# A change to a kernel

A Trainium2 kernel in Tile. Each change is traced through the code before it is run; then its result is given, and at the end why.

## The inputs

From the reference program:

~~~python
D_MODEL = 1024
BATCH = 1
SEQ = 1024
DEPTH = 1
HEAD_DIM = 64
DIL_PAIRS = ((128, 1), (512, 4), (2048, 16))
N_DIL_GROUPS = len(DIL_PAIRS)
HEADS_PER_DIL_GROUP = 4
N_DIL_HEADS = N_DIL_GROUPS * HEADS_PER_DIL_GROUP
DIL_WIDTH = N_DIL_HEADS * HEAD_DIM
DIL_OUT_WIDTH = HEADS_PER_DIL_GROUP * HEAD_DIM
N_FOX_HEADS = 8
FOX_WIDTH = N_FOX_HEADS * HEAD_DIM
FOX_BLOCK = 128
N_BRANCHES = 2
D_FF = -(-8 * D_MODEL // (3 * 256)) * 256
RMS_EPS = 1e-6
NEG_INF = -1e30
ATTN_SCALE = HEAD_DIM ** -0.5
IN_COLS = 3 * DIL_WIDTH + 3 * FOX_WIDTH + N_FOX_HEADS + N_BRANCHES * D_MODEL
kernel_name = 'hybrid_dilated_fox_gated_block'
_drawn_inputs = setup_inputs
def setup_inputs(seed: int = 0) -> dict:
    key = jax.random.key(seed)
    ks = jax.random.split(key, 13)
    f32 = jnp.float32
    def dense(k, shape, fan_in, gain=1.0):
        return jax.random.normal(k, shape, f32) * (gain * fan_in ** -0.5)
    return {
        'x': jax.random.normal(ks[0], (BATCH, SEQ, D_MODEL), f32),
        'norm_mix_g': 1.0 + 0.01 * jax.random.normal(ks[1], (DEPTH, D_MODEL), f32),
        'w_in': dense(ks[2], (DEPTH, D_MODEL, IN_COLS), D_MODEL),
        'b_fgt': jax.random.uniform(ks[3], (DEPTH, N_FOX_HEADS), f32, 1.0, 4.0),
        'b_gate': 0.01 * jax.random.normal(ks[4], (DEPTH, N_BRANCHES * D_MODEL), f32),
        'w_dil_out': dense(ks[5], (DEPTH, DIL_OUT_WIDTH, D_MODEL), DIL_OUT_WIDTH),
        'w_fox_out': dense(ks[6], (DEPTH, FOX_WIDTH, D_MODEL), FOX_WIDTH),
        'w_out': dense(ks[7], (DEPTH, D_MODEL, D_MODEL), D_MODEL),
        'norm_ffn_g': 1.0 + 0.01 * jax.random.normal(ks[8], (DEPTH, D_MODEL), f32),
        'w_ffn_in': dense(ks[9], (DEPTH, D_MODEL, 2 * D_FF), D_MODEL),
        'w_ffn_down': dense(ks[10], (DEPTH, D_FF, D_MODEL), D_FF),
        'norm_final_g': 1.0 + 0.01 * jax.random.normal(ks[11], (D_MODEL,), f32),
    }
def setup_inputs(seed=0):
    import zlib
    import numpy as np
    out = dict(_drawn_inputs(seed))
    spreads = {}
    factors = {'norm_mix_g': 8.0, 'b_gate': 30.178, 'norm_ffn_g': 34.111, 'norm_final_g': 31.996}
    for name, (base, spread) in spreads.items():
        noise = np.random.default_rng([zlib.crc32(name.encode()), seed]).standard_normal(out[name].shape)
        drawn = base * np.exp(spread * noise) if base else spread * noise
        out[name] = __import__('jax').numpy.asarray(drawn.astype(out[name].dtype))
    for name, factor in factors.items():
        out[name] = (out[name] * factor).astype(out[name].dtype)
    return out
~~~

## The kernel

This version passes the check below. Parts that the changes do not touch are left out, as marked.

~~~python
from contextlib import ExitStack
import concourse.bass as bass
import concourse.tile as tile
from concourse import bass_isa, mybir
from concourse.masks import make_identity
from concourse._compat import with_exitstack
F32 = mybir.dt.float32
F32R = mybir.dt.float32r
I32 = mybir.dt.int32
AF = mybir.ActivationFunctionType
ALU = mybir.AluOpType
PSUM = bass.MemoryType.PSUM
P = 128
D = 1024
S = 1024
KT = D // P
NT = S // P
HALF = 512
DH = 64
SCALE = DH ** -0.5
EPS = 1e-6
DIL_W = 768
FOX_W = 512
FOX0 = 3 * DIL_W
# ... lines 25 to 28 left out
NEG = -1e30
BIG = 1e33
SLOPES = [2.0 ** (-8.0 * k / 12.0) for k in range(1, 13)]
class Pair:
    def __init__(self, hi, lo):
        self.hi, self.lo = hi, lo
    def __getitem__(self, idx):
        return Pair(self.hi[idx], self.lo[idx])
# ... lines 37 to 53 left out
):
# ... lines 55 to 57 left out
    def pool_of(name, bufs, side="left"):
        return tc.tile_pool(name=name, bufs=bufs, side=side, reuse_waits="tile")
    wpool = ctx.enter_context(tc.tile_pool(name="wpool", bufs=2))
    cpool = ctx.enter_context(tc.tile_pool(name="cpool", bufs=1))
    small = ctx.enter_context(tc.tile_pool(name="small", bufs=4))
    right = ctx.enter_context(tc.tile_pool(name="right", bufs=1, side="right")).tile([P, 88], F32, name="right")
# ... lines 64 to 68 left out
    dpool = ctx.enter_context(tc.tile_pool(name="dpool", bufs=1, space=bass.MemoryType.DRAM))
    o_dram = dpool.tile([6, P, S], F32, name="o_dram")
    uid = [0]
    def nm(s):
        uid[0] += 1
        return f"{s}_{uid[0]}"
    def pd():
        return psd.tile([P, HALF], F32, tag="d", name=nm("pd"))
    def split(hi, lo, src):
        nc.scalar.activation(out=hi, in_=src, func=AF.Copy)
        return nc.vector.tensor_tensor(out=lo, in0=src, in1=hi.bitcast(F32), op=ALU.subtract)
    def mm3(psum, w, m, start, stop):
        nc.tensor.matmul(psum, w.hi, m.hi, start=start, stop=False)
        nc.tensor.matmul(psum, w.hi, m.lo, start=False, stop=False)
        last_mm[0] = nc.tensor.matmul(psum, w.lo, m.hi, start=False, stop=stop)
    last_mm = [None]
    last_w = [None]
    def load_w(src, kt, n, tag="w", bufs=2, pool=None, chunk=None, rpool=None, rbufs=2, shared=0, between=None):
        pool = pool or wpool
        row = -(-n // P) * P
        hi = pool.tile([P, kt, row], F32R, tag=tag + "h", name=nm("wh"), bufs=bufs)
        lo = pool.tile([P, kt, row], F32R, tag=tag + "l", name=nm("wl"), bufs=bufs)
        chunk = chunk or n
        for c0 in range(0, n, chunk):
            cs = slice(c0, min(n, c0 + chunk))
            own = rpool and c0 >= shared
            raw = (rpool if own else wpool).tile([P, kt, cs.stop - c0], F32, tag="wr", name=nm("wr"),
                                                 bufs=rbufs if own else 2)
# ... lines 97 to 104 left out
    ones = cpool.tile([P, P], F32, name="ones")
# ... lines 106 to 130 left out
    def norm_transpose(xt, gain, hT, col, pool, by_sqrt, bufs=2):
# ... lines 132 to 137 left out
        for k0 in range(0, KT, 4):
# ... lines 139 to 162 left out
    hT_all = Pair(hT_t[:, 0], hT_t[:, 1])
    hT = [hT_all[:, :, hh * HALF:(hh + 1) * HALF] for hh in range(2)]
    g_dram = dpool.tile([2 * KT, P, S], F32, name="g_dram")
    fqk_dram = dpool.tile([2, 4, 2, P, S], F32, name="fqk_dram")
    vf_dram = dpool.tile([NT, P, FOX_W], F32, name="vf_dram")
    dqk_dram = dpool.tile([2, 3, 2, P, S], F32, name="dqk_dram")
    vd_dram = dpool.tile([3, NT, P, 256], F32, name="vd_dram")
    STR = ((1, 4, 8), (1, 8, 8))
# ... lines 171 to 175 left out
    def ahead(pool, c0, dst, dl=1, sc=1.0):
# ... lines 177 to 182 left out
        for hh in range(2):
            st = pool.tile([P, dl, n], F32, tag="fst", name=nm("fst"), bufs=2)
            nc.scalar.activation(out=st[:], in_=view(pf[hh][:], dl), func=AF.Copy, scale=sc)
            nc.scalar.dma_start(out=residues(dst, dl, hh), in_=st[:])
    def dil_cols(u, g, a):
        return a * DIL_W + g * 256 + u * P
    TWOS = [[(0, g, a) for g in range(2)] for a in range(2)] + [[(0, 2, a), (1, 0, a)] for a in range(2)]
    TWOS.append([(1, g, 0) for g in (1, 2)])
    BESIDE = [(1, g, 1) for g in (1, 2)]
    B11, B21 = hT[0][:, :4], hT[0][:, 4:]
    B12, B22 = hT[1][:, :4], hT[1][:, 4:]
    def raw_w(src):
        t = wpool.tile([P, KT, P], F32, tag="wr", name=nm("wr"), bufs=2)
# ... lines 196 to 201 left out
    def left_side(pool, rg, ru, bufs):
        def pair(k, tag, bufs):
            return Pair(*[pool.tile([P, k, P], F32R, tag=tag + n, name=nm("w" + n), bufs=bufs) for n in "hl"])
        def fill(w, raw):
# ... lines 206 to 223 left out
    def projections(pool, T, c, dst, dls, sc, hl=False):
        T1, T2, T3, T4 = T
        def put(i, hh, op):
            st = pool.tile([P, dls[i], HALF // dls[i]], F32, tag="qo", name=nm("qo"), bufs=4)
            op(st[:], dls[i])
            if hl:
                flat = st[:].rearrange("p r i -> p (r i)")
                hi = pool.tile([P, HALF], F32R, tag="qh", name=nm("qh"), bufs=2)
                split(hi[:], flat, flat)
                d = dst[i][:, :, hh * HALF:(hh + 1) * HALF]
                nc.scalar.dma_start(out=d[0], in_=hi[:].bitcast(F32))
                nc.gpsimd.dma_start(out=d[1], in_=flat)
            else:
                nc.gpsimd.dma_start(out=residues(dst[i], dls[i], hh), in_=st[:])
        cc, v2, v3 = [pool.tile([P, HALF], F32, tag=n, name=nm(n), bufs=1) for n in ("cc", "v2", "v3")]
        A1, S12, S34, A22 = left_side(pool, *[raw_w(w_in[:, c0:c0 + P]) for c0 in c], 1)
        b1, b2, b3 = pd(), pd(), pd()
        def copy(out, bank, r=1):
            nc.scalar.activation(out=out, in_=view(bank[:], r), func=AF.Copy, scale=sc)
        def join(out, bank, other, r=1):
            p, q = view(bank[:], r), view(other[:], r)
            if sc == 1.0:
                nc.vector.tensor_tensor(out=out, in0=p, in1=q, op=ALU.add)
            else:
                nc.vector.scalar_tensor_tensor(out=out, in0=p, scalar=sc, in1=q, op0=ALU.mult, op1=ALU.add)
        flat = view(cc[:], 1), view(v2[:], 1), view(v3[:], 1)
        prod(b1, A1[:, :4], B11, True)
        copy(flat[0], b1)
        prod(b2, S12[:, 4:], T2, True)
        join(flat[1], b2, cc)
        prod(b1, A1[:, 4:], B21)
        put(0, 0, lambda o, r: copy(o, b1, r))
        prod(b2, S34[:, :4], T3)
        join(flat[2], b2, cc)
        prod(b3, S12[:, :4], T1, True)
        put(1, 1, lambda o, r: join(o, b3, v3, r))
        prod(b2, A22, T4)
        put(1, 0, lambda o, r: join(o, b2, cc, r))
        prod(b3, S34[:, 4:], B22)
        put(0, 1, lambda o, r: join(o, b3, v2, r))
# ... lines 264 to 267 left out
    half = [slice(0, 64), slice(64, 128)]
    def finish(pool, po, den, o):
        dn = pool.tile([P, HALF], F32, tag="den", name=nm("den"), bufs=1)
# ... lines 271 to 273 left out
        nc.vector.tensor_tensor(out=dn[:], in0=den[:], in1=rn[:], op=ALU.mult)
        nc.vector.scalar_tensor_tensor(out=dn[:], in0=dn[:], scalar=2.0, in1=rn[:],
                                       op0=ALU.subtract, op1=ALU.mult)
        nc.vector.scalar_tensor_tensor(out=o, in0=po[:], scalar=-1.0, in1=dn[:],
                                       op0=ALU.mult, op1=ALU.mult)
    def turns(ops):
        done = []
        for two in zip(*ops[::-1]):
            for o, a, b in two:
# ... lines 283 to 286 left out
                else:
                    with tc.issue_after(done[0].ins), tc.issue_after(done[1].ins):
                        mm()
    lf = cpool.tile([P, NT, 8], F32, name="lf")
    negc = cpool.tile([P, NT, 8], F32, name="negc")
    w0_ctx = pool_of("w0", 1, side="right")
    w0pool = w0_ctx.__enter__()
    def load_wv(w, cols):
        for c0, n, at in cols:
            raw = wpool.tile([P, KT, n], F32, tag="wr" if n == P else "wf", name=nm("wr"), bufs=2 if n == P else 1)
            nc.sync.dma_start(out=raw[:], in_=w_in[:, c0:c0 + n].rearrange("(k p) c -> p k c", p=P))
            last = split(w.hi[:, :, at:at + n], w.lo[:, :, at:at + n], raw[:])
        return last
    with pool_of("foxv", 2) as vpool:
        xts = []
        def load_x():
            i = len(xts)
            if i < NT:
                xts.append(vpool.tile([P, D], F32, tag="xt", name=nm("xt"), bufs=4))
                nc.sync.dma_start(out=xts[i][:], in_=x[i * P:(i + 1) * P, :])
        load_x()
        gain1 = load_gain(vpool, norm_mix_g)
        nc.gpsimd.memset(ones[:], 1.0)
        bg = cpool.tile([P, 16], F32, name="bg")
        bf = cpool.tile([P, 8], F32, name="bf")
        nc.gpsimd.dma_start(out=bf[0:1, :], in_=b_fgt[0:1, :])
        with nc.allow_non_contiguous_dma("per-partition gate bias"):
            nc.gpsimd.dma_start(out=bg[:], in_=b_gate[0].rearrange("(k p) -> p k", p=P))
        nc.gpsimd.partition_broadcast(bf[:], bf[0:1, :])
        wv = load_w(w_in[:, FOX0 + 2 * FOX_W:FGT0], KT, FOX_W, tag="wv", bufs=1, pool=vpool,
                    chunk=P, rpool=vpool, rbufs=3, shared=2 * P, between=load_x)
        def values(i):
            hh, c = divmod(i * P, HALF)
            st = vpool.tile([P, FOX_W], F32, tag="vst", name=nm("vst"), bufs=2)
            n = 256 if i < 2 else FOX_W
            for c0 in range(0, FOX_W, n):
                pv = pd()
                for k in range(KT):
                    mm3(pv[:, :n], hT[hh][:, k, c:c + P], wv[:, k, c0:c0 + n], k == 0, k == KT - 1)
                nc.vector.tensor_copy(st[:, c0:c0 + n], pv[:, :n])
            nc.gpsimd.dma_start(out=vf_dram[i], in_=st[:])
        for i in range(NT):
            load_x()
            hh, c = divmod(i * P, HALF)
            norm_transpose(xts[i][:], gain1, hT[hh], c, vpool, False)
            if i == NT - 3:
                w0 = Pair(*[w0pool.tile([P, KT, 264], F32R, name=nm("w0"), bufs=1) for _ in range(2)])
                load_wv(w0, [(2 * DIL_W, 128, 0), (2 * DIL_W + 128, 128, 128), (FGT0, 8, 256)])
# ... lines 335 to 479 stand in the diff
                pt = pd()
                kj = kx[e][:, j * P:(j + 1) * P]
                nc.tensor.matmul(pt[:, HALF - n:], kj, qx[e][:, qs], start=True, stop=False)
                nc.tensor.matmul(pt[:, HALF - n:], kj, ql[e][:, qs], start=False, stop=True)
                Lj = L[:, off[j]:off[j + 1]]
                c0 = HALF - width[j]
                nc.scalar.activation(out=Lj, in_=pt[:, c0:], func=AF.Identity,
                                     bias=negc[:, j, h:h + 1])
                if j >= 4 * b:
                    nc.gpsimd.affine_select(out=Lj[:, :P], in_=Lj[:, :P], compare_op=ALU.is_ge,
                                            fill=NEG, base=0, pattern=[[1, P]], channel_multiplier=-1)
                if j == 0:
                    if b == 0:
                        nc.vector.tensor_copy(Mx[:, :P], Lj[:, :P])
# ... lines 494 to 500 stand in the diff
            nj = 4 * b + 4
            runs = [(j, j + 2) for j in range(0, 4 * b, 2)] + [(j, j + 1) for j in range(4 * b, nj)]
            for j0, j1 in runs:
                Lr = L[:, off[j0]:off[j1]]
                n = j1 - j0
                c0 = HALF - width[j0]
                if n == 1:
                    nc.vector.tensor_tensor(out=Lr, in0=Lr, in1=Mx[:, c0:], op=ALU.subtract)
# ... lines 509 to 515 stand in the diff
                c0 = HALF - width[j]
                if j == 1 and c0:
                    nc.vector.tensor_copy(Mx[:, :c0], L[:, :c0])
                prev = L[:, c0:HALF] if j == 1 else Mx[:, c0:]
                nc.vector.tensor_tensor(out=Mx[:, c0:], in0=prev, in1=L[:, off[j]:off[j + 1]], op=ALU.add)
        def fox_values(pool, scs, pr, b):
            nj = 4 * b + 4
            for sc in scs:
                fox_exp(sc, b)
            po, den = pd(), pd()
# ... lines 526 to 550 stand in the diff
        for u, g, a in BESIDE:
            ahead(fpool, dil_cols(u, g, a), dqk_dram[u, g, a], STR[a][g], (SCALE, 1.0)[a])
        vd, last_pv = [None, None, None], [None]
# ... lines 554 to 570 stand in the diff
                pts = [pd(), pd()]
                ms = [P if j < NT - 1 else 64 for j in range(4 * jj, 4 * jj + 4)]
                turns([[(pts[e][:, i * P:i * P + m], rows(0, 1, e)[:, 0, j * P:(j + 1) * P],
                         rows(0, 0, e)[:, 0, j * P + b:j * P + 2 * m:2])
                        for i, (j, m) in enumerate(zip(range(4 * jj, NT), ms))] for e in range(2)])
                for e in range(2):
                    for a, m, w in ((0, 4, P),) if jj == 0 else ((0, 3, P), (3, 1, 64)):
                        nc.vector.scalar_tensor_tensor(
                            out=L0[e][:, 4 * jj + a:4 * jj + a + m, :w], scalar=-SLOPES[2 * u + e],
                            in0=R0[:, b:2 * w:2].unsqueeze(1).broadcast_to([P, m, w]),
                            in1=pts[e][:, a * P:a * P + m * w].rearrange("p (a c) -> p a c", a=m),
                            op0=ALU.mult, op1=ALU.add)
            pts = [pd(), pd()]
            turns([[(pts[e][:, i * P:(i + 1) * P], rows(2, 1, e)[:, b + 2 * i], rows(2, 0, e)[:, b + 2 * i])
                    for i in range(4)] for e in range(2)])
            for e in range(2):
                nc.vector.scalar_tensor_tensor(
                    out=L2[e][:], in0=R2[:].unsqueeze(1).broadcast_to([P, 4, P]), scalar=-SLOPES[8 + 2 * u + e],
                    in1=pts[e][:].rearrange("p (a c) -> p a c", a=4), op0=ALU.mult, op1=ALU.add)
            for r2 in range(2):
                r = b + 2 * r2
                pts = [pd(), pd()]
                turns([[(pts[e][:, kb * 256:kb * 256 + 256], rows(1, 1, e)[:, r + 4 * kb], rows(1, 0, e)[:, r])
                        for kb in range(2)] for e in range(2)])
                for e in range(2):
                    nc.vector.scalar_tensor_tensor(
                        out=L1[e][:, r2], in0=R1[:], scalar=-4.0 * SLOPES[4 + 2 * u + e],
                        in1=pts[e][:].rearrange("p (k i) -> p k i", k=2), op0=ALU.mult, op1=ALU.add)
# ... lines 599 to 609 stand in the diff
            nc.vector.tensor_copy(M0[:, 0], L0[:, 0, :64])
            nc.vector.tensor_tensor(out=M0[:, 1:], in0=L0[:, 1:, :64], in1=L0[:, :NT - 1, 64:], op=op)
            nc.vector.tensor_tensor(out=M2, in0=M2, in1=L2[:], op=op)
            for kb in range(2):
                nc.vector.tensor_tensor(out=M1, in0=M1, in1=L1[:, :, kb], op=op)
        def dil_exp(sc):
            L0, L1, L2, Mx = sc
            M0, M1, M2 = by_query(Mx)
            nc.vector.tensor_tensor(out=L0[:, :, :64], in0=L0[:, :, :64], in1=M0, op=ALU.subtract)
            nc.vector.tensor_tensor(out=L0[:, :NT - 1, 64:], in0=L0[:, :NT - 1, 64:], in1=M0[:, 1:],
                                    op=ALU.subtract)
            nc.scalar.activation(out=L0[:, :NT - 1], in_=L0[:, :NT - 1], func=AF.Exp)
            nc.scalar.activation(out=L0[:, NT - 1, :64], in_=L0[:, NT - 1, :64], func=AF.Exp)
            nc.vector.tensor_tensor(out=L2[:], in0=L2[:], in1=M2, op=ALU.subtract)
            nc.scalar.activation(out=L2[:], in_=L2[:], func=AF.Exp)
            for kb in range(2):
                nc.vector.tensor_tensor(out=L1[:, :, kb], in0=L1[:, :, kb], in1=M1, op=ALU.subtract)
            nc.scalar.activation(out=L1[:], in_=L1[:], func=AF.Exp)
            over_keys(sc, ALU.add)
        def dil_values(pool, scs, u, b):
            for sc in scs:
                dil_exp(sc)
            po, den = pd(), pd()
            todo = []
            for e in (1, 0):
                L0, L1, L2, _ = scs[e]
                p0, p1, p2 = po[half[e], :], *[po[half[e], :].rearrange(*v, **n) for *v, n in (
                    ("p (i r) -> p r i", dict(r=2)), ("p (m c) -> p c m", dict(c=4)))]
                one = [(p1[:, r2], 1, b + 2 * r2 + 4 * kb, L1[:, r2, kb]) for r2 in range(2) for kb in range(2)]
                one += [(p2[:, c2], 2, b + 2 * c2, L2[:, c2]) for c2 in range(4)]
                for j in range(NT):
                    m = P if j < NT - 1 else 64
                    one.append((p0[:, j * 64:j * 64 + m], 0, j, L0[:, j, :m]))
                todo.append(one)
            n = len(todo[0])
            for i in range(n):
                for e, one in zip((1, 0), todo):
                    dst, g, tt, src = one[i]
# ... lines 648 to 672 stand in the diff
                    ring["L1"] += [ov2[:, i * S:(i + 1) * S].rearrange("p (a b c) -> p a b c", a=2, b=2)
                                   for i in range(2)]
                if pend:
# ... lines 676 to 681 stand in the diff
            ahead(fpool, GATE0 + n * P, g_dram[n])
    with pool_of("gates", 2) as mpool:
        def land():
            return mpool.tile([P, S], F32, tag="land", name=nm("land"), bufs=4)
        ohl = {}
        def load_o(br, c0, n):
            o = Pair(mpool.tile([P, n, S], F32R, name=nm("oh"), bufs=1),
                     mpool.tile([P, n, S], F32R, name=nm("ol"), bufs=1))
            for c in range(n):
                raw = land()
                nc.gpsimd.dma_start(out=raw[:], in_=o_dram[c0 + c])
                if br == 0:
                    split(*[t[:, c].rearrange("p (i b) -> p b i", b=2) for t in (o.hi, o.lo)],
                          raw[:].rearrange("p (b i) -> p b i", b=2))
                else:
                    split(o.hi[:, c], o.lo[:, c], raw[:])
            ohl[br] = o
        def merge(br, dt):
            gt = land()
            nc.sync.dma_start(out=gt[:], in_=g_dram[br * KT + dt])
            nc.scalar.activation(out=gt[:], in_=gt[:], func=AF.Sigmoid,
                                 bias=bg[:, br * 8 + dt:br * 8 + dt + 1])
            if br == 1:
                ms[dt] = mpool.tile([P, S], F32, tag="m", name=nm("m"), bufs=LAG + 2)
            def evac(hh, pt):
                hs = slice(hh * HALF, (hh + 1) * HALF)
                m, g = ms[dt][:, hs], gt[:, hs]
                if br == 1:
                    nc.vector.tensor_tensor(out=m, in0=pt[:], in1=g, op=ALU.mult)
                else:
                    nc.vector.tensor_tensor(out=g, in0=pt[:], in1=g, op=ALU.mult)
                    nc.vector.tensor_tensor(out=m, in0=m, in1=g, op=ALU.add)
                    split(hT[hh].hi[:, dt], hT[hh].lo[:, dt], m)
            wsrc, kt = ((w_dil_out, 2), (w_fox_out, 4))[br]
            w = load_w(wsrc[:, dt * P:(dt + 1) * P], kt, P)
# ... lines 717 to 719 left out
        for n, (br, dt) in enumerate(merge_order):
# ... lines 721 to 723 left out
    f_ctx.__exit__(None, None, None)
    x1_dram = dpool.tile([NT, P, D], F32, name="x1_dram")
    x_ctx = pool_of("xpool", 1, side="right")
    x1 = x_ctx.__enter__().tile([P, NT, D], F32, name="x1")
    with pool_of("wout", 2) as mpool:
        gain2 = load_gain(mpool, norm_ffn_g)
        for c0 in range(0, D, HALF):
            ws = []
            for hh in range(2):
                pts = [pd() for _ in range(4)]
                def mms(t, k):
                    mm3(pts[t][:], hT[hh][:, k, t * P:(t + 1) * P], ws[k // 2][:, k % 2], k == 0, k == KT - 1)
                def take(t):
                    xs = x1[:, 4 * hh + t, c0:c0 + HALF]
                    nc.vector.tensor_tensor(out=xs, in0=pts[t][:], in1=xs, op=ALU.add)
                    if c0 > 0:
                        nc.scalar.dma_start(out=x1_dram[4 * hh + t], in_=x1[:, 4 * hh + t, :])
                        norm_transpose(x1[:, 4 * hh + t, :], gain2, hT[hh], t * P, mpool, True, 4)
                if hh == 0:
                    for k in range(KT):
                        if k % 2 == 0:
                            src = w_out[k * P:(k + 2) * P, c0:c0 + HALF]
# ... lines 746 to 762 left out
    t_ctx = pool_of("comb", 1)
    tT = t_ctx.__enter__().tile([P, 2, 3, 4, HALF], F32R, name="tT")
    T2, T3, T4 = [Pair(tT[:, 0, i], tT[:, 1, i]) for i in range(3)]
    T1 = B12
# ... lines 767 to 770 left out
    f1 = k_ctx.__enter__().tile([P, 4, HALF], F32, name="f1")
    with pool_of("first", 2) as fpool:
# ... lines 773 to 790 left out
        f2, f3, f4 = [fpool.tile([P, 4, HALF], F32, name=nm("f"), bufs=1) for _ in range(3)]
        def vec(out, p, q, op=ALU.subtract):
            nc.vector.tensor_tensor(out=out[:], in0=p[:], in1=q[:], op=op)
        def back(out, b):
            vec(out, b.hi.bitcast(F32), b.lo.bitcast(F32), ALU.add)
# ... lines 796 to 810 left out
    with pool_of("up", 1) as fpool:
        def tmp(n):
            return fpool.tile([P, HALF], F32, tag=n, name=nm(n), bufs=1)
# ... lines 814 to 844 left out
    groups, at = [], 0
# ... lines 846 to 848 left out
    with pool_of("down", 1) as fpool:
        acc = fpool.tile([P, NT, D], F32, name="acc", bufs=1)
        for gi, grp in enumerate(groups):
            last = gi == len(groups) - 1
# ... lines 853 to 911 left out
    for i, (shape, dtype) in enumerate(_OUTS):
# ... lines 913 to 919 left out
~~~

## The check

Each version is built for the chip and then run in the instruction-level simulator with its race detector on. The run must end, and the outputs must be finite and agree with the reference within bounds. A version can fail by a data race, a semaphore race, a deadlock, NaN or inf, wrong values, a read of memory that it has not written, or a refusal by the build. The simulator fills memory that was never written with NaN and refuses most reads of bytes that still belong to an earlier tile. Tile gives a tile its slot at its first write; tiles of one tag take their slots in the order in which the code first writes them, while other ready work may be reordered; a deadlock over slots is found when the kernel is built.

## Change 1, to the kernel above

~~~diff
--- before.py
+++ after.py
@@ -335,145 +335,150 @@
             if i > 0:
                 values(i - 1)
         values(NT - 1)
-    with pool_of("comb1", 1) as tpool:
-        T3, T2, T1, T4 = [Pair(t[:, 0], t[:, 1]) for t in (
-            tpool.tile([P, 2, 4, HALF], F32R, name=nm("tT")) for _ in range(4))]
-        T = T1, T2, T3, T4
-        def form(k0):
-            ks = slice(k0, k0 + 2)
-            f1, f2, f3, f4 = [wpool.tile([P, 2, HALF], F32, tag=t, name=nm("f"), bufs=2)
-                              for t in ("wh", "wh", "wl", "wl")]
-            def vec(out, p, q, op=ALU.subtract):
-                nc.vector.tensor_tensor(out=out[:], in0=p[:], in1=q[:], op=op)
-            def back(out, b):
-                vec(out, b.hi[:, ks].bitcast(F32), b.lo[:, ks].bitcast(F32), ALU.add)
-            def keep(t, f):
-                split(t.hi[:, ks], t.lo[:, ks], f[:])
-            back(f3, B11)
-            back(f2, B12)
-            back(f4, B22)
-            vec(f1, f2, f3)
-            keep(T1, f1)
-            vec(f2, f4, f2)
-            keep(T3, f2)
-            vec(f4, f4, f1)
-            keep(T2, f4)
-            back(f3, B21)
-            vec(f3, f3, f4)
-            keep(T4, f3)
-        with pool_of("dilv", 1) as vpool:
-            sts = [vpool.tile([P, 512], F32, name=nm("vst"), bufs=1) for _ in range(2)]
-            w12 = Pair(*[vpool.tile([P, KT, 512], F32R, name=nm("wv"), bufs=1) for _ in range(2)])
-            last = load_wv(w12, [(2 * DIL_W + 256 + i * P, P, i * P) for i in range(4)])
-            for g0, w, n in ((0, w0, 264), (1, w12, 512)):
-                for tt in range(NT):
-                    pv = pd()
-                    for k in range(KT):
-                        st = hT_all[:, k, tt * P:(tt + 1) * P] if g0 == 0 else hT_all[:, k, tt::8]
-                        mm3(pv[:, :n], st, w[:, k, :n], k == 0, k == KT - 1)
-                    st = sts[tt % 2]
-                    m = n // 256 * 256
-                    nc.scalar.activation(out=st[:, :m], in_=pv[:, :m], func=AF.Copy)
-                    if g0 == 0:
-                        nc.vector.tensor_tensor(out=lf[:, tt, :], in0=pv[:, 256:264], in1=bf[:], op=ALU.add)
-                        nc.scalar.dma_start(out=vd_dram[0, tt], in_=st[:, :m])
-                    else:
-                        nc.scalar.dma_start(out=vd_dram[1:3, tt].rearrange("g p c -> p g c"),
-                                            in_=st[:].rearrange("p (g c) -> p g c", g=2))
-            with tc.issue_after(last.ins):
-                form(0)
-                form(2)
-        w0_ctx.__exit__(None, None, None)
-        def decay(sums, az, u, t1, tot):
-            nc.gpsimd.memset(sums[:], 1.0)
-            nc.gpsimd.affine_select(out=sums[:, 0], in_=sums[:, 0], compare_op=ALU.is_ge, fill=0.0, base=0,
+    t_ctx = pool_of("comb1", 1)
+    tpool = t_ctx.__enter__()
+    def place(n, name, dtype=F32R):
+        return tpool.tile([P, 2 * S], dtype, tag=f"T{n}", name=name, bufs=1)
+    T = [Pair(*[place(2 * n + i, nm("tT"))[:].rearrange("p (k c) -> p k c", k=4) for i in range(2)]) for n in range(4)]
+    T1, T2, T3, T4 = T
+    def form(k0):
+        ks = slice(k0, k0 + 2)
+        f1, f2, f3, f4 = [wpool.tile([P, 2, HALF], F32, tag=t, name=nm("f"), bufs=2)
+                          for t in ("wh", "wh", "wl", "wl")]
+        def vec(out, p, q, op=ALU.subtract):
+            nc.vector.tensor_tensor(out=out[:], in0=p[:], in1=q[:], op=op)
+        def back(out, b):
+            vec(out, b.hi[:, ks].bitcast(F32), b.lo[:, ks].bitcast(F32), ALU.add)
+        def keep(t, f):
+            split(t.hi[:, ks], t.lo[:, ks], f[:])
+        back(f3, B11)
+        back(f2, B12)
+        back(f4, B22)
+        vec(f1, f2, f3)
+        keep(T1, f1)
+        vec(f2, f4, f2)
+        keep(T3, f2)
+        vec(f4, f4, f1)
+        keep(T2, f4)
+        back(f3, B21)
+        vec(f3, f3, f4)
+        keep(T4, f3)
+    with pool_of("dilv", 1) as vpool:
+        sts = [vpool.tile([P, 512], F32, name=nm("vst"), bufs=1) for _ in range(2)]
+        w12 = Pair(*[vpool.tile([P, KT, 512], F32R, name=nm("wv"), bufs=1) for _ in range(2)])
+        last = load_wv(w12, [(2 * DIL_W + 256 + i * P, P, i * P) for i in range(4)])
+        for g0, w, n in ((0, w0, 264), (1, w12, 512)):
+            for tt in range(NT):
+                pv = pd()
+                for k in range(KT):
+                    st = hT_all[:, k, tt * P:(tt + 1) * P] if g0 == 0 else hT_all[:, k, tt::8]
+                    mm3(pv[:, :n], st, w[:, k, :n], k == 0, k == KT - 1)
+                st = sts[tt % 2]
+                m = n // 256 * 256
+                nc.scalar.activation(out=st[:, :m], in_=pv[:, :m], func=AF.Copy)
+                if g0 == 0:
+                    nc.vector.tensor_tensor(out=lf[:, tt, :], in0=pv[:, 256:264], in1=bf[:], op=ALU.add)
+                    nc.scalar.dma_start(out=vd_dram[0, tt], in_=st[:, :m])
+                else:
+                    nc.scalar.dma_start(out=vd_dram[1:3, tt].rearrange("g p c -> p g c"),
+                                        in_=st[:].rearrange("p (g c) -> p g c", g=2))
+        with tc.issue_after(last.ins):
+            form(0)
+            form(2)
+    w0_ctx.__exit__(None, None, None)
+    def decay(sums, az, u, t1, tot):
+        nc.gpsimd.memset(sums[:], 1.0)
+        nc.gpsimd.affine_select(out=sums[:, 0], in_=sums[:, 0], compare_op=ALU.is_ge, fill=0.0, base=0,
+                                pattern=[[1, P]], channel_multiplier=-1)
+        z = lf[:].rearrange("p a b -> p (a b)")
+        nc.vector.tensor_scalar(out=t1[:], in0=z, scalar1=-1.0, scalar2=None, op0=ALU.mult)
+        nc.vector.tensor_tensor(out=az[:], in0=z, in1=t1[:], op=ALU.min)
+        nc.scalar.activation(out=az[:], in_=az[:], func=AF.Exp)
+        nc.vector.tensor_scalar(out=u[:], in0=az[:], scalar1=1.0, scalar2=None, op0=ALU.add)
+        nc.vector.tensor_scalar(out=t1[:], in0=u[:], scalar1=-1.0, scalar2=None, op0=ALU.add)
+        nc.vector.tensor_tensor(out=az[:], in0=az[:], in1=t1[:], op=ALU.subtract)
+        nc.vector.reciprocal(out=t1[:], in_=u[:])
+        nc.vector.tensor_tensor(out=az[:], in0=az[:], in1=t1[:], op=ALU.mult)
+        nc.scalar.activation(out=u[:], in_=u[:], func=AF.Ln)
+        nc.vector.tensor_tensor(out=az[:], in0=az[:], in1=u[:], op=ALU.add)
+        nc.vector.scalar_tensor_tensor(out=z, in0=z, scalar=0.0, in1=az[:],
+                                       op0=ALU.min, op1=ALU.subtract)
+        pc = pd()
+        nc.tensor.matmul(pc[:, 0:64], sums[:, 0], z, start=True, stop=True)
+        nc.tensor.matmul(pc[:, 64:128], sums[:, 1], z, start=True, stop=True)
+        nc.vector.tensor_copy(tot[:], pc[:, 64:128].rearrange("p (a b) -> p a b", a=NT))
+        for i in range(1, NT - 1):
+            nc.vector.tensor_tensor(out=tot[:, i, :], in0=tot[:, i, :], in1=tot[:, i - 1, :], op=ALU.add)
+        nc.vector.tensor_scalar(out=negc[:, 0, :], in0=pc[:, 0:8], scalar1=-1.0, scalar2=None,
+                                op0=ALU.mult)
+        nc.vector.scalar_tensor_tensor(out=negc[:, 1:, :],
+                                       in0=pc[:, 8:64].rearrange("p (a b) -> p a b", b=8), scalar=-1.0,
+                                       in1=tot[:, 0:NT - 1, :], op0=ALU.mult, op1=ALU.subtract)
+    with pool_of("proj", 1) as upool:
+        cums = [upool.tile([P] + d, F32, name=n, bufs=1) for n, d in (
+            ("sums", [2, P]), ("az", [NT * 8]), ("u", [NT * 8]), ("t1", [NT * 8]), ("tot", [NT, 8]))]
+        for pr in range(0, 4, 2):
+            for a in range(2):
+                c0 = FOX0 + a * FOX_W + pr * P
+                projections(upool, T, (c0, c0 + P), [fqk_dram[a, pr + i] for i in range(2)], (1, 1),
+                            (SCALE, 1.0)[a], True)
+            if pr == 0:
+                decay(*cums)
+        for two in TWOS:
+            projections(upool, T, [dil_cols(*t) for t in two], [dqk_dram[t] for t in two],
+                        [STR[a][g] for u, g, a in two], (SCALE, 1.0)[two[0][2]])
+    def quarter(t, i, n=S):
+        return t[:, i * n:(i + 1) * n]
+    qx, kx, ql = [[quarter(place(n, name), e) for e in range(2)] for n, name in ((4, "qx"), (5, "kx"), (2, "ql"))]
+    mx, dl1, dl2 = [place(n, name, F32) for n, name in ((3, "mx"), (6, "dl1"), (7, "dl2"))]
+    v_half = [place(n, nm("v"), F32)[:] for n in range(2)]
+    vf = [v.rearrange("p (t a b d) -> p t a b d", t=NT // 2, a=4, b=2) for v in v_half]
+    def maxima(b):
+        return [quarter(mx, 2 * b + e, HALF) for e in range(2)]
+    f_ctx = pool_of("beside", 1, "right")
+    fpool = f_ctx.__enter__()
+    with pool_of("attention", 1) as apool:
+        R0 = apool.tile([P, 256], F32, name="R0", bufs=1)
+        R1 = apool.tile([P, 2, 256], F32, name="R1", bufs=1)
+        R2 = apool.tile([P, P], F32, name="R2", bufs=1)
+        def tables():
+            ri, r1 = quarter(dl2, 0, 256).bitcast(I32), quarter(dl2, 1, HALF).bitcast(I32)
+            odd, oddf = quarter(dl2, 2, P).bitcast(I32), quarter(dl2, 3, P)
+            r1 = r1.rearrange("p (a c) -> p a c", a=2)
+            nc.gpsimd.iota(out=ri, pattern=[[1, 256]], base=0, channel_multiplier=-1)
+            nc.vector.tensor_copy(R0[:], ri)
+            nc.vector.tensor_scalar(out=R2[:], in0=R0[:, :P], scalar1=8.0, scalar2=None, op0=ALU.mult)
+            nc.gpsimd.affine_select(out=R0[:], in_=R0[:], compare_op=ALU.is_ge, fill=BIG, base=0,
+                                    pattern=[[1, 256]], channel_multiplier=-1)
+            nc.gpsimd.affine_select(out=R0[:], in_=R0[:], compare_op=ALU.is_ge, fill=BIG, base=P,
+                                    pattern=[[-1, 256]], channel_multiplier=1)
+            nc.gpsimd.affine_select(out=R2[:], in_=R2[:], compare_op=ALU.is_ge, fill=BIG, base=0,
                                     pattern=[[1, P]], channel_multiplier=-1)
-            z = lf[:].rearrange("p a b -> p (a b)")
-            nc.vector.tensor_scalar(out=t1[:], in0=z, scalar1=-1.0, scalar2=None, op0=ALU.mult)
-            nc.vector.tensor_tensor(out=az[:], in0=z, in1=t1[:], op=ALU.min)
-            nc.scalar.activation(out=az[:], in_=az[:], func=AF.Exp)
-            nc.vector.tensor_scalar(out=u[:], in0=az[:], scalar1=1.0, scalar2=None, op0=ALU.add)
-            nc.vector.tensor_scalar(out=t1[:], in0=u[:], scalar1=-1.0, scalar2=None, op0=ALU.add)
-            nc.vector.tensor_tensor(out=az[:], in0=az[:], in1=t1[:], op=ALU.subtract)
-            nc.vector.reciprocal(out=t1[:], in_=u[:])
-            nc.vector.tensor_tensor(out=az[:], in0=az[:], in1=t1[:], op=ALU.mult)
-            nc.scalar.activation(out=u[:], in_=u[:], func=AF.Ln)
-            nc.vector.tensor_tensor(out=az[:], in0=az[:], in1=u[:], op=ALU.add)
-            nc.vector.scalar_tensor_tensor(out=z, in0=z, scalar=0.0, in1=az[:],
-                                           op0=ALU.min, op1=ALU.subtract)
-            pc = pd()
-            nc.tensor.matmul(pc[:, 0:64], sums[:, 0], z, start=True, stop=True)
-            nc.tensor.matmul(pc[:, 64:128], sums[:, 1], z, start=True, stop=True)
-            nc.vector.tensor_copy(tot[:], pc[:, 64:128].rearrange("p (a b) -> p a b", a=NT))
-            for i in range(1, NT - 1):
-                nc.vector.tensor_tensor(out=tot[:, i, :], in0=tot[:, i, :], in1=tot[:, i - 1, :], op=ALU.add)
-            nc.vector.tensor_scalar(out=negc[:, 0, :], in0=pc[:, 0:8], scalar1=-1.0, scalar2=None,
-                                    op0=ALU.mult)
-            nc.vector.scalar_tensor_tensor(out=negc[:, 1:, :],
-                                           in0=pc[:, 8:64].rearrange("p (a b) -> p a b", b=8), scalar=-1.0,
-                                           in1=tot[:, 0:NT - 1, :], op0=ALU.mult, op1=ALU.subtract)
-        with pool_of("proj", 1) as upool:
-            cums = [upool.tile([P] + d, F32, name=n, bufs=1) for n, d in (
-                ("sums", [2, P]), ("az", [NT * 8]), ("u", [NT * 8]), ("t1", [NT * 8]), ("tot", [NT, 8]))]
-            for pr in range(0, 4, 2):
-                for a in range(2):
-                    c0 = FOX0 + a * FOX_W + pr * P
-                    projections(upool, T, (c0, c0 + P), [fqk_dram[a, pr + i] for i in range(2)], (1, 1),
-                                (SCALE, 1.0)[a], True)
-                if pr == 0:
-                    decay(*cums)
-            for two in TWOS:
-                projections(upool, T, [dil_cols(*t) for t in two], [dqk_dram[t] for t in two],
-                            [STR[a][g] for u, g, a in two], (SCALE, 1.0)[two[0][2]])
-    f_ctx = pool_of("beside", 1)
-    fpool = f_ctx.__enter__()
-    R0 = fpool.tile([P, 256], F32, name="R0", bufs=1)
-    R1 = fpool.tile([P, 2, 256], F32, name="R1", bufs=1)
-    R2 = fpool.tile([P, P], F32, name="R2", bufs=1)
-    with pool_of("dilm", 1) as mpool:
-        ri = mpool.tile([P, 256], I32, name="ri", bufs=1)
-        nc.gpsimd.iota(out=ri[:], pattern=[[1, 256]], base=0, channel_multiplier=-1)
-        nc.vector.tensor_copy(R0[:], ri[:])
-        nc.vector.tensor_scalar(out=R2[:], in0=R0[:, :P], scalar1=8.0, scalar2=None, op0=ALU.mult)
-        nc.gpsimd.affine_select(out=R0[:], in_=R0[:], compare_op=ALU.is_ge, fill=BIG, base=0,
-                                pattern=[[1, 256]], channel_multiplier=-1)
-        nc.gpsimd.affine_select(out=R0[:], in_=R0[:], compare_op=ALU.is_ge, fill=BIG, base=P,
-                                pattern=[[-1, 256]], channel_multiplier=1)
-        nc.gpsimd.affine_select(out=R2[:], in_=R2[:], compare_op=ALU.is_ge, fill=BIG, base=0,
-                                pattern=[[1, P]], channel_multiplier=-1)
-        odd = mpool.tile([P, P], I32, name="odd", bufs=1)
-        oddf = mpool.tile([P, P], F32, name="oddf", bufs=1)
-        nc.vector.tensor_scalar(out=odd[:], in0=ri[:, :P], scalar1=1, scalar2=None, op0=ALU.bitwise_and)
-        nc.vector.tensor_copy(oddf[:], odd[:])
-        nc.vector.scalar_tensor_tensor(out=R2[:], in0=oddf[:], scalar=BIG, in1=R2[:],
-                                       op0=ALU.mult, op1=ALU.add)
-        r1 = mpool.tile([P, 2, 256], I32, name="r1", bufs=1)
-        nc.gpsimd.iota(out=r1[:], pattern=[[-1, 2], [1, 256]], base=0, channel_multiplier=-2)
-        nc.vector.tensor_copy(R1[:], r1[:])
-        nc.gpsimd.affine_select(out=R1[:], in_=R1[:], compare_op=ALU.is_ge, fill=BIG, base=0,
-                                pattern=[[-1, 2], [1, 256]], channel_multiplier=-2)
-        nc.gpsimd.affine_select(out=R1[:], in_=R1[:], compare_op=ALU.is_ge, fill=BIG, base=P,
-                                pattern=[[1, 2], [-1, 256]], channel_multiplier=2)
-    with pool_of("attention", 1) as apool:
-        def fox_qk(pool, ql, pr):
-            qx = [pool.tile([P, S], F32R, tag=f"qx{e}", name=nm("qx"), bufs=1) for e in range(2)]
-            kx = [pool.tile([P, S], F32R, tag=f"kx{e}", name=nm("kx"), bufs=1) for e in range(2)]
+            nc.vector.tensor_scalar(out=odd, in0=ri[:, :P], scalar1=1, scalar2=None, op0=ALU.bitwise_and)
+            nc.vector.tensor_copy(oddf[:], odd)
+            nc.vector.scalar_tensor_tensor(out=R2[:], in0=oddf, scalar=BIG, in1=R2[:],
+                                           op0=ALU.mult, op1=ALU.add)
+            nc.gpsimd.iota(out=r1, pattern=[[-1, 2], [1, 256]], base=0, channel_multiplier=-2)
+            nc.vector.tensor_copy(R1[:], r1)
+            nc.gpsimd.affine_select(out=R1[:], in_=R1[:], compare_op=ALU.is_ge, fill=BIG, base=0,
+                                    pattern=[[-1, 2], [1, 256]], channel_multiplier=-2)
+            nc.gpsimd.affine_select(out=R1[:], in_=R1[:], compare_op=ALU.is_ge, fill=BIG, base=P,
+                                    pattern=[[1, 2], [-1, 256]], channel_multiplier=2)
+        def fox_qk(pr):
             eng = nc.gpsimd if pr == 0 else nc.scalar
             for e in range(2):
                 q, k = [fqk_dram[a, pr, :, half[e], :] for a in range(2)]
                 for to, src in ((kx, k), (qx, (q[0], q[0]))):
                     for i in range(2):
-                        eng.dma_start(out=to[e][half[i], :].bitcast(F32), in_=src[i])
-                eng.dma_start(out=ql[e][:DH, :].bitcast(F32), in_=q[1])
-            return qx, ql, kx
-        def fox_scores(pool, qk, h, b):
-            qx, ql, kx = qk
+                        eng.dma_start(out=to[e][half[i]].bitcast(F32), in_=src[i])
+                eng.dma_start(out=ql[e][:DH].bitcast(F32), in_=q[1])
+        def fox_scores(pool, h, b):
             e = h % 2
             nj = 4 * b + 4
             width = [HALF - P * max(0, j - 4 * b) for j in range(nj)]
             off = [sum(width[:j]) for j in range(nj + 1)]
             L = pool.tile([P, off[nj]], F32, tag=f"L{b}", name=nm("L"), bufs=2)
-            Mx = pool.tile([P, HALF], F32, tag="Mx", name=nm("Mx"), bufs=4)
+            Mx = maxima(b)[e]
             for j in range(nj):
                 n = max(width[j], 256)
                 qs = slice((b + 1) * HALF - n, (b + 1) * HALF)
@@ -494,7 +499,7 @@
                 else:
                     prev = L[:, c0:HALF] if j == 1 else Mx[:, c0:]
                     nc.vector.tensor_tensor(out=Mx[:, c0:], in0=prev, in1=Lj, op=ALU.max)
-            nc.gpsimd.partition_all_reduce(Mx[:], Mx[:], P, bass_isa.ReduceOp.max)
+            nc.gpsimd.partition_all_reduce(Mx, Mx, P, bass_isa.ReduceOp.max)
             return L, Mx, width, off
         def fox_exp(sc, b):
             L, Mx, width, off = sc
@@ -509,7 +514,7 @@
                 else:
                     L3 = Lr.rearrange("p (a c) -> p a c", a=n)
                     nc.vector.tensor_tensor(out=L3, in0=L3,
-                                            in1=Mx[:].unsqueeze(1).broadcast_to([P, n, HALF]),
+                                            in1=Mx.unsqueeze(1).broadcast_to([P, n, HALF]),
                                             op=ALU.subtract)
                 nc.scalar.activation(out=Lr, in_=Lr, func=AF.Exp)
             for j in range(1, nj):
@@ -526,25 +531,25 @@
             for j in range(nj - 1, -1, -1):
                 for e in (1, 0):
                     L, _, width, off = scs[e]
-                    nc.tensor.matmul(po[half[e], HALF - width[j]:], vf[:, j, pr, e], L[:, off[j]:off[j + 1]],
+                    nc.tensor.matmul(po[half[e], HALF - width[j]:], vf[j // 4][:, j % 4, pr, e], L[:, off[j]:off[j + 1]],
                                      start=(j == nj - 1), stop=(j == 0), skip_group_check=True)
             for e in (1, 0):
-                nc.tensor.matmul(den[half[e], :], ones[:, :64], scs[e][1][:], start=True, stop=True)
+                nc.tensor.matmul(den[half[e], :], ones[:, :64], scs[e][1], start=True, stop=True)
             o = pool.tile([P, HALF], F32, tag="o", name=nm("o"), bufs=2)
             finish(pool, po, den, o[:])
             nc.gpsimd.dma_start(out=o_dram[2 + pr, :, b * HALF:(b + 1) * HALF], in_=o[:])
         pend = None
-        ql = [apool.tile([P, S], F32R, tag=f"ql{e}", name=f"ql{e}", bufs=1) for e in range(2)]
-        for e in range(2):
-            nc.vector.memset(ql[e][DH:, :].bitcast(F32), 0.0)
         for pr in range(4):
-            qk = fox_qk(apool, ql, pr)
+            fox_qk(pr)
             if pr == 0:
-                vf = apool.tile([P, NT, 4, 2, DH], F32, tag="v", name="vf", bufs=1)
-                nc.gpsimd.dma_start(out=vf[:].rearrange("p t a b d -> p t (a b d)"),
-                                    in_=vf_dram.rearrange("t p c -> p t c"))
+                for e in range(2):
+                    nc.vector.memset(ql[e][DH:].bitcast(F32), 0.0)
+                for i, t in enumerate(vf):
+                    nc.gpsimd.dma_start(out=t.rearrange("p t a b d -> p t (a b d)"),
+                                        in_=vf_dram[4 * i:4 * i + 4].rearrange("t p c -> p t c"))
+                tables()
             for b in range(2):
-                unit = [fox_scores(apool, qk, 2 * pr + e, b) for e in range(2)], pr, b
+                unit = [fox_scores(apool, 2 * pr + e, b) for e in range(2)], pr, b
                 if pend:
                     fox_values(apool, *pend)
                 pend = unit
@@ -554,17 +559,16 @@
         def load_vd(g):
             nc.gpsimd.dma_start(out=vd[g].rearrange("p t a b d -> p t (a b d)"),
                                 in_=vd_dram[g].rearrange("t p c -> p t c"))
-        def dil_qk(pool, u):
+        def dil_qk(u):
             qk = [[None, None] for _ in range(3)]
             for g in range(3):
                 for a in range(2):
-                    qk[g][a] = pool.tile([P, STR[a][g], S // STR[a][g]], F32, tag=f"{'q' if g else 'k'}{'l' if g > 1 else 'x'}{a}",
-                                         name=nm("dqk"), bufs=1)
-                    nc.scalar.dma_start(out=qk[g][a][:].rearrange("p r i -> p (r i)"), in_=dqk_dram[u, g, a])
+                    qk[g][a] = (kx, qx, ql)[g][a].bitcast(F32).rearrange("p (r i) -> p r i", r=STR[a][g])
+                    nc.scalar.dma_start(out=qk[g][a].rearrange("p r i -> p (r i)"), in_=dqk_dram[u, g, a])
             return qk
         def dil_scores(pool, qk, u, b):
             L0, L2, L1 = [ring[n][2 * b:2 * b + 2] for n in ("L0", "L2", "L1")]
-            Mx = [pool.tile([P, HALF], F32, tag="Mx", name=nm("Mx"), bufs=4) for e in range(2)]
+            Mx = maxima(b)
             def rows(g, a, e):
                 return qk[g][a][half[e]]
             for jj in range(2):
@@ -599,11 +603,11 @@
             scs = list(zip(L0, L1, L2, Mx))
             for sc in scs:
                 over_keys(sc, ALU.max)
-                nc.gpsimd.partition_all_reduce(sc[3][:], sc[3][:], P, bass_isa.ReduceOp.max)
+                nc.gpsimd.partition_all_reduce(sc[3], sc[3], P, bass_isa.ReduceOp.max)
             return scs
         def by_query(Mx):
-            return (Mx[:].rearrange("p (a c) -> p a c", a=NT), Mx[:].rearrange("p (i r) -> p r i", r=2),
-                    Mx[:].rearrange("p (m c) -> p c m", c=4))
+            return (Mx.rearrange("p (a c) -> p a c", a=NT), Mx.rearrange("p (i r) -> p r i", r=2),
+                    Mx.rearrange("p (m c) -> p c m", c=4))
         def over_keys(sc, op):
             L0, L1, L2, Mx = sc
             M0, M1, M2 = by_query(Mx)
@@ -648,25 +652,24 @@
                     last_pv[0] = nc.tensor.matmul(dst, vd[g][:, tt, u, e], src, start=(i == 0), stop=(i == n - 1),
                                                   skip_group_check=True)
             for e in (1, 0):
-                nc.tensor.matmul(den[half[e], :], ones[:, :64], scs[e][3][:], start=True, stop=True)
+                nc.tensor.matmul(den[half[e], :], ones[:, :64], scs[e][3], start=True, stop=True)
             o = pool.tile([P, HALF], F32, tag="o", name=nm("o"), bufs=2)
             finish(pool, po, den, o[:])
             nc.gpsimd.dma_start(out=o_dram[u, :, b * HALF:(b + 1) * HALF], in_=o[:])
-        dims = dict(L0=[NT, P], L2=[4, P], L1=[2, 2, 256])
-        ring = {n: [apool.tile([P] + d, F32, tag=n if n == "L0" else "d" + n, name=nm(n), bufs=4 if n == "L2" else 2)
-                    for _ in range(4 if n == "L2" else 2)] for n, d in dims.items()}
+        ring = {"L0": [apool.tile([P, NT, P], F32, tag="L0", name=nm("L0"), bufs=2) for _ in range(2)],
+                "L1": [quarter(dl1, i).rearrange("p (a b c) -> p a b c", a=2, b=2) for i in range(2)],
+                "L2": [quarter(dl2, i, HALF).rearrange("p (a b) -> p a b", a=4) for i in range(4)]}
         def over():
             return apool.tile([P, 3 * S], F32, tag="L1", name=nm("over"), bufs=2)
         for u in range(2):
-            qk = dil_qk(apool, u)
+            qk = dil_qk(u)
             for b in range(2):
                 scs = dil_scores(apool, qk, u, b)
                 if u == b == 0:
                     fox_values(apool, *pend)
                     pend = None
-                    vd01 = apool.tile([P, 2, NT, 2, 2, DH], F32, tag="v", name="vd01", bufs=1)
                     ov1, ov2 = over(), over()
-                    vd[:] = vd01[:, 0], vd01[:, 1], ov1[:, :2 * S].rearrange("p (t a b d) -> p t a b d", t=NT, a=2, b=2)
+                    vd[:] = [t.rearrange("p (t a b d) -> p t a b d", t=NT, a=2, b=2) for t in (*v_half, ov1[:, :2 * S])]
                     for g in range(3):
                         load_vd(g)
                     ring["L0"] += [t.rearrange("p (a b) -> p a b", a=NT) for t in (ov1[:, 2 * S:], ov2[:, 2 * S:])]
@@ -676,6 +679,7 @@
                     dil_values(apool, *pend)
                 pend = scs, u, b
         dil_values(apool, *pend)
+    t_ctx.__exit__(None, None, None)
     for i, (br, dt) in enumerate(merge_order):
         n = br * KT + dt
         with tc.issue_after(last_pv[0].ins) if i == 2 * KT - 1 else ExitStack():
~~~

### Trace

1. The diff in order.
   - `comb1` becomes an open context `t_ctx`. `place(n, name, dtype)` makes `[P, 2*S]` tiles with tag `T{n}` and bufs=1, and T1..T4 become views of tags T0..T7.
   - `form`, `dilv`, `decay` and `proj` are only dedented.
   - New views: qx on T4, kx on T5, ql on T2; mx on T3, dl1 on T6, dl2 on T7; v_half on T0 and T1.
   - `beside` moves to the right side. R0, R1 and R2 move to `attention`, and their scratch moves into dl2.
   - `fox_qk`, `fox_scores` and `dil_qk` use the shared views. Mx comes from `maxima(b)`.
   - vf is split in two, vd reuses v_half, and the rings L1 and L2 use dl1 and dl2.
   - `t_ctx` exits after the last `dil_values`.

2. Projection operands. `T = [Pair(*[place(2 * n + i, ...)...rearrange("p (k c) -> p k c", k=4) for i in range(2)]) for n in range(4)]` gives T1 = tags 0 and 1, T2 = 2 and 3, T3 = 4 and 5, T4 = 6 and 7. Each tile has 2048 elements = 4 × 512. `T1, T2, T3, T4 = T` matches `T1, T2, T3, T4 = T` inside `projections`, and `keep` writes through `t.hi[:, ks]`. Each tag has one tile here, so nothing competes yet.

3. Later tiles of the same tags. mx, dl1, dl2 and the two v_half tiles are made by one `place` call each. Each first write must wait for the T tile of that tag to be released after the last product of `proj`. None of those products depends on attention work, so that handover closes.

4. qx, kx and ql. The line is `[[quarter(place(n, name), e) for e in range(2)] for n, name in (...)]`. How many tiles does it make? The inner comprehension evaluates `place(n, name)` for e=0 and again for e=1. Tag T5 therefore gets the projection tile, then tile A holding `kx[0]` (elements 0..1023 of A), then tile B holding `kx[1]` (elements 1024..2047 of B). The same holds for T4 and T2. With bufs=1 there is one slot per tag, so A and B cannot both be live, although the two halves would not overlap in bytes.

5. When must A and B be live? In `fox_qk(0)`, e=0 writes `kx[0]`, `qx[0]` and `ql[0]`, and A takes the T5 slot. Then e=1 runs `eng.dma_start(out=to[e][half[i]]..., in_=src[i])` on `kx[1]`, the first write of B. It needs A's release, and a release depends on all of A's accessors. These include the matmuls of `fox_scores(.., 0, 0)` (b=0, e=0), those of `fox_scores(.., 0, 1)` (b=1, e=0), the reloads for pr=1..3, and the `dil_qk` loads into `kx[0]` with their reads.

6. Can A's accessors all finish without B? Take b=0, e=0: four `pt = pd()` tiles, matmuls with `kj = kx[0][...]`, all possible. Next in code, b=0, e=1: four more `pd()` tiles of tag "d", first written by matmuls reading `kx[1]`, which is B. Then b=1, e=0: eight more `pd()` tiles, first written by matmuls reading `kx[0]`. Tiles of one tag are first written in code order, so the b=1, e=0 matmuls come after the b=0, e=1 matmuls. Those need B's data, B needs A's release, and A's release needs the b=1, e=0 matmuls. The cycle is closed.

7. Could a schedule dodge it? The reload for pr=1 is a further A accessor, issued after B's first write. The L tag "L0" with bufs=2 adds the same constraint: the head 2 tile follows the head 1 tile, which is filled from B. More slots of "d" would not alter the first-write order. Even the last `dil_qk(1)` write to `kx[0]` belongs to A. No schedule avoids it.

8. Do the duplicate names matter? `name` is "qx" for both calls. The printed lines do not show whether the builder objects to a repeated tile name, so nothing rests on this.

9. maxima. mx is a single tile: quarters 2b+e of 512, four in all, filling 2048. `dil_scores` at u=0, b=0 writes quarters 0 and 1 while the pending fox unit has b=1 and uses quarters 2 and 3. Disjoint.

10. tables. In dl2, ri is 0..255, odd is 256..383, oddf is 384..511 and r1 is 512..1023. No overlap, and ring L2 later takes the same tile, ordered by tracked accesses. The iota and `affine_select` operands are SBUF, which GpSimd may touch.

11. Values. `vf[j // 4][:, j % 4, pr, e]` for j=7 reads half 1, row 3, loaded from `vf_dram[4:8]`, row 7. Each half is 4×4×2×64 = 2048 elements. vd views of 8×2×2×64 = 2048 fit v_half, and `load_vd` is traced after the last `fox_values`, so those reads precede it.

12. ql. Rows DH and up are zeroed at pr=0, and `dil_qk` overwrites all rows only after fox scores are finished. The contents would be sound if both tiles could be live.

13. Pool sides. `w0` leaves the right side before `beside` enters it. `comb1` on the left outlives `attention` and exits after it. Stack order holds.

14. Weighing. The layouts of mx, dl1, dl2, vf and vd hold up. The double `place` call puts two simultaneously needed tiles on each one-slot tag T2, T4 and T5, and the order of first writes on tag "d" turns that into a certain wait cycle. Since slot deadlocks are found at build time, this should be met before any numerical effect. A refusal over the repeated name is a smaller possibility. The forecast is a deadlock over slots.

Verdict before the run: it deadlocks (chance of passing: 6 in 100).

### Result

The version deadlocked.

~~~text
DeadlockException: Deadlock detected!
Tile ql_2467 (needed by I-2491, InstDMACopy from kernel.py::474) is waiting for a slot of tag 'T2' of pool 'comb1' (bufs=1); all of that tag's slots are held by ql_2466.
Tile kx_2465 (needed by I-2487, InstDMACopy from kernel.py::473) is waiting for a slot of tag 'T5' of pool 'comb1' (bufs=1); all of that tag's slots are held by kx_2464.
Tile qx_2463 (needed by I-2489, InstDMACopy from kernel.py::473) is waiting for a slot of tag 'T4' of pool 'comb1' (bufs=1); all of that tag's slots are held by qx_2462.
Tile wh_729_5459 (needed by I-5463, InstActivation from kernel.py::78) is waiting for a slot of tag 'wh' of pool 'wpool' (bufs=2); all of that tag's slots are held by wh_705_5326, wh_718_5411.
Tile wr_745_5537 (needed by I-5538, InstDMACopy from kernel.py::97) is waiting for a slot of tag 'wr' of pool 'wpool' (bufs=2); all of that tag's slots are held by wr_731_5461, wr_738_5499.
If the tiles on a line above must be live at the same time, raise bufs= for their tag or give some of them another tag.
  line 919, in kernel: with _tile.TileContext(nc, schedule_with_timeline_sim=True) as tc:
~~~

## Trying a fix

Steps 4 to 6 found this: `ql_2466`, `kx_2464` and `qx_2462` are the e=0 tiles holding T2, T5 and T4; `ql_2467`, `kx_2465` and `qx_2463` are the e=1 tiles. The `wpool` lines likely follow from that stall. `place` must run once per name.

~~~diff
--- before.py
+++ after.py
@@ -430,5 +430,6 @@
     def quarter(t, i, n=S):
         return t[:, i * n:(i + 1) * n]
-    qx, kx, ql = [[quarter(place(n, name), e) for e in range(2)] for n, name in ((4, "qx"), (5, "kx"), (2, "ql"))]
+    qkl = [place(n, name) for n, name in ((4, "qx"), (5, "kx"), (2, "ql"))]
+    qx, kx, ql = [[quarter(t, e) for e in range(2)] for t in qkl]
     mx, dl1, dl2 = [place(n, name, F32) for n, name in ((3, "mx"), (6, "dl1"), (7, "dl2"))]
     v_half = [place(n, nm("v"), F32)[:] for n in range(2)]
~~~

Both halves of qx, kx and ql now lie in one tile each, so T2, T4 and T5 hand over once, from the projection tile. Two halves of 1024 fill its 2048 elements exactly, and no space is added. Later reloads are ordered as accesses inside one live tile. The remaining risk is a second fault in the views or in the moved pools that the build never reached; steps 9 to 13 make that unlikely. Chance of passing: 86 in 100.

The patched version passed the check.

The pass confirms that the second `place` call per name was the whole fault. The `wpool` reading was a guess that leaned on left-out lines; those waits went away with no edit to that pool. The patch cures the fault and gives up no part of the change. The layouts passed only together, none tested alone, and the patched version was not run on a chip.

## Why change 1 failed

The deciding rule is the stated Tile behaviour: a tile takes its slot at its first write, and tiles of one tag are first written in code order. Two tiles of a one-slot tag therefore cannot both be live. Before the change the tags were `f"qx{e}"`, `f"kx{e}"` and `f"ql{e}"`, so each half had a slot of its own.

On a chip. The build stops while the instructions are being ordered, so no program exists and nothing reaches a chip.

The trace in hindsight. Step 4 decided it by counting the `place` calls, and steps 5 and 6 showed that the first tile is still needed while the second waits; these steps hold.

The doubt in step 8 is settled for the build: the message numbers the tiles of a repeated name apart, and the builder went on to ordering. The patched version keeps the changes to mx, dl2, vf, vd and the pool sides that steps 9 to 13 cleared, and it passed the check.

To carry over. When a change turns per-index tiles into views of shared tiles in a one-slot tag, count how often the allocating call runs inside the comprehension. Two views taken from two calls are two tiles, and they deadlock if both must be live.
